# A change to a kernel

A Trainium2 kernel in raw Bass. Each change is traced through the code before it is run; then its result is given, and at the end why.

## The inputs

From the reference program:

~~~python
D_MODEL = 1024
BATCH = 1
SEQ = 256
DEPTH = 2
Q_BLOCK = 128
A_HEADS = 4
A_DH = 64
A_DV = 2 * A_DH
B_HEADS = 8
B_DH = 64
B_PATTERNS = ((128, 1), (512, 4), (2048, 16))
C_HEADS = 8
C_Q_RANK = 384
C_KV_RANK = 256
C_NOPE = 64
C_ROPE = 32
C_DV = 64
ROPE_THETA = 10000.0
N_BRANCHES = 3
BRANCH_WIDTH = A_HEADS * A_DV
MEM_TOKENS = 256
X_HEADS = 4
X_DH = 64
N_GROUPS = 4
EXPERTS_PER_GROUP = 8
N_EXPERTS = N_GROUPS * EXPERTS_PER_GROUP
TOP_K = 2
D_EXPERT = 512
EXPERT_BLOCK = 128
NORM_EPS = 1e-6
COL_SIZES = (A_HEADS * 2 * A_DH, A_HEADS * 2 * A_DH, A_HEADS * A_DV,
             B_HEADS * B_DH, B_HEADS * B_DH, B_HEADS * B_DH,
             C_Q_RANK, C_KV_RANK, C_ROPE, N_BRANCHES * D_MODEL)
IN_COLS = sum(COL_SIZES)
kernel_name = 'hybrid_gated_encoder_block'
_drawn_inputs = setup_inputs
def setup_inputs(seed: int = 0) -> dict:
    key = jax.random.key(seed)
    ks = jax.random.split(key, 32)
    f32 = jnp.float32
    def nrm(k, shape, scale):
        return jax.random.normal(k, shape, f32) * scale
    def gain(k, shape):
        return 1.0 + 0.05 * jax.random.normal(k, shape, f32)
    L, D = DEPTH, D_MODEL
    return {
        'x': nrm(ks[0], (BATCH, SEQ, D), 1.0),
        'mem': nrm(ks[1], (BATCH, MEM_TOKENS, D), 1.0),
        'positions': jnp.broadcast_to(jnp.arange(SEQ, dtype=jnp.int32), (BATCH, SEQ)),
        'mix_norm_g': gain(ks[2], (L, D)),
        'w_in': nrm(ks[3], (L, D, IN_COLS), D ** -0.5),
        'diff_lambda': nrm(ks[4], (L, 4, A_DH), 0.1),
        'diff_subln_g': gain(ks[5], (L, A_DV)),
        'mla_q_norm_g': gain(ks[6], (L, C_Q_RANK)),
        'w_uq': nrm(ks[7], (L, C_Q_RANK, C_HEADS * (C_NOPE + C_ROPE)), C_Q_RANK ** -0.5),
        'mla_kv_norm_g': gain(ks[8], (L, C_KV_RANK)),
        'w_ukv': nrm(ks[9], (L, C_KV_RANK, C_HEADS * (C_NOPE + C_DV)), C_KV_RANK ** -0.5),
        'w_branch': nrm(ks[10], (L, N_BRANCHES, BRANCH_WIDTH, D), BRANCH_WIDTH ** -0.5),
        'w_out': nrm(ks[11], (L, D, D), D ** -0.5),
        'cross_norm_g': gain(ks[12], (L, D)),
        'mem_norm_g': gain(ks[13], (L, D)),
        'w_xq': nrm(ks[14], (L, D, X_HEADS * X_DH), D ** -0.5),
        'w_xkv': nrm(ks[15], (L, D, 2 * X_HEADS * X_DH), D ** -0.5),
        'w_xo': nrm(ks[16], (L, X_HEADS * X_DH, D), (X_HEADS * X_DH) ** -0.5),
        'ffn_norm_g': gain(ks[17], (L, D)),
        'w_group': nrm(ks[18], (L, D, N_GROUPS), D ** -0.5),
        'b_group': nrm(ks[19], (L, N_GROUPS), 0.01),
        'w_router': nrm(ks[20], (L, D, N_EXPERTS), D ** -0.5),
        'b_router': nrm(ks[21], (L, N_EXPERTS), 0.01),
        'w1': nrm(ks[22], (L, N_EXPERTS, D, D_EXPERT), D ** -0.5),
        'w3': nrm(ks[23], (L, N_EXPERTS, D, D_EXPERT), D ** -0.5),
        'w2': nrm(ks[24], (L, N_EXPERTS, D_EXPERT, D), D_EXPERT ** -0.5),
        'final_norm_g': gain(ks[25], (D,)),
    }
def setup_inputs(seed=0):
    import zlib
    import numpy as np
    out = dict(_drawn_inputs(seed))
    spreads = {}
    factors = {'mla_q_norm_g': 3.007, 'mla_kv_norm_g': 2.775, 'cross_norm_g': 3.116, 'b_router': 2.749}
    for name, (base, spread) in spreads.items():
        noise = np.random.default_rng([zlib.crc32(name.encode()), seed]).standard_normal(out[name].shape)
        drawn = base * np.exp(spread * noise) if base else spread * noise
        out[name] = __import__('jax').numpy.asarray(drawn.astype(out[name].dtype))
    for name, factor in factors.items():
        out[name] = (out[name] * factor).astype(out[name].dtype)
    return out
~~~

## The kernel

This version passes the check below. Parts that the changes do not touch are left out, as marked.

~~~python
import math
from contextlib import ExitStack
import concourse.bass as bass
from concourse import mybir
F32 = mybir.dt.float32
I32 = mybir.dt.int32
U32 = mybir.dt.uint32
ALU = mybir.AluOpType
ACT = mybir.ActivationFunctionType
AX_X = mybir.AxisListType.X
P = 128
DEPTH, D, SEQ = 2, 1024, 256
KD = D // P
TT = SEQ // P
A_HEADS, A_DH, A_DV = 4, 64, 128
B_HEADS, B_DH = 8, 64
B_PATTERNS = ((128, 1), (512, 4), (2048, 16))
C_HEADS, C_NOPE, C_ROPE, C_DV = 8, 64, 32, 64
C_Q_RANK, C_KV_RANK = 384, 256
C_DH = C_NOPE + C_ROPE
ROPE_THETA = 10000.0
X_HEADS, X_DH = 4, 64
N_BRANCHES, WIDTH = 3, 512
N_GROUPS, PER_GROUP, N_EXPERTS, D_EXPERT = 4, 8, 32, 512
EPS = 1e-6
TWO_PI = (6.28125, 0.0019350051879882812, 3.0199159795e-07)
NORM_BANKS = (3, 4, 6, 7)
SUM_BANKS = (0, 1, 2, 5)
CROSS_BANKS = (0, 1, 3, 4)
END_BANKS = (5, 2, 0, 1)
ROW_BANKS = (5, 1)
TURN_BANKS = {(1, 0): ((3, 0), (4, 0), (6, 0), (7, 0)), (1, 1): ((0, 0), (2, 0), (0, 2), (2, 2)),
              (2, 0): ((6, 0), (7, 0), (0, 0), (5, 0)), (2, 1): ((1, 0), (7, 2), (0, 2), (5, 2))}
SETUP_ANGLES = 24
ROUTE_STEPS = 24
GROUP_COLS = 8
ROOT_STEPS, HALF_ROOT_STEPS = 10, 12
ROOT_START = 0x5F3759DF
FAR = -1e30
RING = 12
SLOT = 2048
CAP = 32
QUAD = 4
QUADS = N_EXPERTS // QUAD
PASSES = SEQ // CAP
NPB = 3
ROWS_IN, ROWS_OUT = SLOT // D_EXPERT, SLOT // D
CHECK = 4
MEM_SQUARES, MEM_ROOT, MEM_TURN, MEM_KEYS, MEM_VALUES = 2, 3, 5, 6, 7
OFF_AQ, OFF_AK, OFF_AV = 0, 512, 1024
OFF_BQ, OFF_BK, OFF_BV = 1536, 2048, 2560
OFF_CQ, OFF_CKR, OFF_GATE = 3072, 3712, 3744
C_ID, C_BEFORE, C_ONES, C_IOTA, C_GID, C_INV, C_LAM = 0, 128, 256, 384, 417, 449, 450
C_STRIP = 456
STRIP = SEQ + P
C_TURN = C_STRIP + B_HEADS * STRIP
N_CONST = C_TURN + 3 * P
def slopes(n):
    return [2.0 ** (-8.0 * i / n) for i in range(1, n + 1)]
def lam_init(layer):
    return 0.8 - 0.6 * math.exp(-0.3 * layer)
def shape_constants():
    import numpy as np
    c = np.zeros((P, N_CONST), np.float32)
    r = np.arange(P)
    c[:, C_ID:C_ID + P] = r[:, None] == r[None, :]
    c[:, C_BEFORE:C_BEFORE + P] = r[:, None] < r[None, :]
    c[:, C_ONES:C_ONES + P] = 1.0
    half, e = C_ROPE // 2, r % C_ROPE
    same = e[:, None] == e[None, :]
    swap = 1.0 * (e[:, None] == e[None, :] - half) - 1.0 * (e[:, None] == e[None, :] + half)
    strip = r[:, None] // C_ROPE == r[None, :] // C_ROPE
    c[:, C_TURN:] = np.concatenate([same, swap, swap * strip], axis=1)
    c[:, C_IOTA:C_IOTA + N_EXPERTS + 1] = np.arange(N_EXPERTS + 1)
    c[:, C_GID:C_GID + N_EXPERTS] = np.arange(N_EXPERTS) // PER_GROUP
    inv = np.float32(ROPE_THETA) ** (-np.arange(0, C_ROPE, 2, dtype=np.float32) / np.float32(C_ROPE))
    c[:, C_INV] = np.concatenate([inv, inv])[e]
    for layer in range(DEPTH):
        c[:, C_LAM + layer] = lam_init(layer)
        c[:, C_LAM + DEPTH + layer] = 1.0 - lam_init(layer)
    dist = np.abs(np.arange(STRIP)[None, :] - P - r[:, None])
    times = sum((dist % dil == 0) & (dist <= win // (2 * dil) * dil) for win, dil in B_PATTERNS)
    many = np.where(times > 0, np.log(np.maximum(times, 1)), FAR)
    for h, s in enumerate(slopes(B_HEADS)):
        c[:, C_STRIP + h * STRIP:C_STRIP + (h + 1) * STRIP] = many - s * dist
# ... lines 86 to 91 stand in the diff
EARLY_DOUBLES = ("aq", "ak", "av", "bq", "bk", "bv")
AQ, AK, AV, BQ, BK, BV = range(6)
GATES = [(_pair, _n) for _pair in range(4) for _n in range(N_BRANCHES)]
GATE_DOUBLES = [(2 * _i, 2 * _i + 1) for _i in range(6)]
T_BRANCH = {}
def gate_col(g):
    return OFF_GATE + GATES[g][1] * D + GATES[g][0] * 256
def add_double(low, high):
    DOUBLES.append(len(TURNS))
    TURNS.extend([("in", low), ("in", high), ("sums", 0), ("sums", 1)])
def add_gates(n):
    add_double(*[gate_col(g) for g in GATE_DOUBLES[n]])
def add_branches(pair):
    for n in range(N_BRANCHES):
        T_BRANCH[pair, n] = len(TURNS) + n // 2
    TURNS.extend([("branch01", pair), ("branch2", pair)])
for _at in (OFF_AQ, OFF_AK, OFF_AV, OFF_BQ, OFF_BK):
    add_double(_at, _at + 256)
T_C = len(TURNS)
TURNS += [("in", OFF_CQ), ("in", OFF_CQ + 256), ("in_last", 3584)]
add_double(OFF_BV, OFF_BV + 256)
T_UQ = len(TURNS)
TURNS += [("uq", 0), ("uq", 384), ("ukv", 0)]
add_gates(0)
add_gates(1)
add_branches(0)
add_gates(2)
add_branches(1)
add_gates(3)
add_gates(4)
add_branches(2)
add_gates(5)
add_branches(3)
ND = len(DOUBLES)
NE = len(EARLY_DOUBLES)
DOUBLE_BANKS = [(0, 2, 1), (5, 3, 5), (2, 4, 2), (6, 7, 6), (0, 1, 0), (1, 0, 1),
                (0, 1, 0), (1, 0, 1), (5, 6, 5), (2, 3, 2), (4, 5, 4), (7, 2, 7)]
# ... lines 129 to 139 stand in the diff
TURNS += [("out", (_half, _kg)) for _half in range(2) for _kg in range(2)]
EXTRA = 10
AHEAD = [KD + i for i in range(7)] + [2 * KD, 2 * KD + 1, KD - 1]
AGAIN, AGAIN_AT = [KD - 2, KD - 1], [4, 5]
EMPTY = -(len(TURNS) - EXTRA - len(AGAIN)) % RING
Q_BASE = len(TURNS) - EXTRA - len(AGAIN)
PER_QUAD = 2 * KD + 2 * (D_EXPERT // P)
PER_LAYER = Q_BASE + QUADS * PER_QUAD + EMPTY
assert PER_QUAD % RING == 0 and PER_LAYER % RING == 0
CUT = len(TURNS) + RING
CUT_COLS = ((0, 512, 1), (512, 1024, 2), (1024, 2048, QUAD))
JOBS = [(n, T_C + i, 1, e) for i, (n, e) in enumerate([("c0", "dve"), ("c1", "dve"), ("c2", "dve")])]
JOBS += [("kr", None, 0, "dve"), ("cs", None, 0, "act"),
         ("cq0", T_UQ, 0, "act"), ("cqr", T_UQ, 1, "act"), ("cq1", T_UQ + 1, 1, "act"),
         ("ck0", T_UQ + 2, 0, "act"), ("cr", None, 0, "dve"), ("ck1", T_UQ + 2, 0, "dve"),
         ("as0", None, 0, "act"), ("as1", None, 0, "act"),
         ("cv0", T_UQ + 2, 0, "dve"), ("cv1", T_UQ + 2, 1, "dve")]
JOB_NAMES = [j[0] for j in JOBS]
FILL = {4: ["c0"], 6: ["c1"], 7: ["c2"], 8: ["kr", "cs"], 12: ["cq0"], 13: ["cqr", "cq1"], 14: ["ck0", "cr"],
        15: ["ck1", "as0", "as1"], 16: ["cv0"], 17: ["cv1"]}
HALF_FILL = {3: "c0", 5: "c1"}
assert JOB_NAMES == [n for i in sorted(FILL) for n in FILL[i]]
A0, B0, C0, X0, NI = 0, 8, 16, 24, 28
PRODUCED = X0 // 2 + NI - X0
OUTS = 14
SQUARES, SQUARES_AT = 12, {1: 0, 2: 4, 3: 8}
TURNED, TURNED_AT = 12, (0, 4, 8)
COPIES, COPIES_AT, COPIES_DVE = 10, (0, 2, 6), 8
END_ROOT_STEPS = 6
ROOTS = 4 * HALF_ROOT_STEPS + 2 * END_ROOT_STEPS
ROOTS_AT = {n: 2 * (n - 1) * HALF_ROOT_STEPS for n in (1, 2, 3)}
def unit(i):
    return divmod(i, 2) if i < X0 else (X0 // 2 + (i - X0) % 2, (i - X0) // 2)
LAG_T, LAG_PV, LAG_OUT = 2, 3, 4
def count_before(kind, n):
    return sum(kind(j) for j in JOBS[:n + 1])
def bass_hybrid_encoder(nc, x_in, mem_in, pos_in, mix_norm_g, w_in, diff_lambda, diff_subln_g, mla_q_norm_g,
                        w_uq, mla_kv_norm_g, w_ukv, w_branch, w_out, cross_norm_g, mem_norm_g, w_xq, w_xkv,
                        w_xo, ffn_norm_g, w_group, b_group, w_router, b_router, w1, w3, w2, final_norm_g,
                        consts, out):
    ctx = ExitStack()
    with ctx:
        def sb(name, shape, dt=F32):
            return ctx.enter_context(nc.sbuf_tensor(name, shape, dt))
        def sem(name):
            return ctx.enter_context(nc.semaphore(name))
        ring = sb("ring", [P, RING, SLOT])
        con = sb("con", [P, C_STRIP])
        shared = sb("shared", [P, B_HEADS * STRIP + 5 * SEQ])
        strips = shared[:, 0:B_HEADS * STRIP]
        cT = shared[:, B_HEADS * STRIP:].rearrange("p (c n) -> p c n", n=SEQ)
        x = sb("x", [P, TT, D])
        h = sb("h", [P, TT, D])
        hT = sb("hT", [P, KD, SEQ])
        gain = sb("gain", [P, D])
        q0 = sb("q0", [P, KD, SEQ])
        k0 = sb("k0", [P, 4, 2 * SEQ])
        v0 = sb("v0", [P, TT, 512])
        q1 = sb("q1", [P, 4, SEQ])
        k1 = sb("k1", [P, 4, 2 * SEQ])
        v1 = sb("v1", [P, TT, 512])
        kx_wide = sb("kx_wide", [P, 2, 4 * SEQ])
        kx = kx_wide[:, 0, 0:2 * SEQ].rearrange("p (a n) -> p a n", a=2)
        ka, kb = (k[:, 0:2, :].rearrange("p a (b n) -> p (a b) n", n=SEQ) for k in (k0, k1))
        vx = sb("vx", [P, TT, 256])
        prob = sb("prob", [P, NPB, 2, SEQ])
        probT = sb("probT", [P, 2, 2, TT, P])
        oa = sb("oa", [P, 4, SEQ])
        wide = kx_wide[:, 1, :].rearrange("p (a n) -> p a n", a=4)
        dist = sb("dist", [P, TT, SEQ])
        ropes = sb("ropes", [P, 2, SEQ])
        small = sb("small", [P, 64])
        flag = sb("flag", [P, 1], I32)
        gcol = sb("gcol", [P, DEPTH, 6])
        xcol = sb("xcol", [P, 2, KD])
        mcol = sb("mcol", [P, KD])
        mixcol = small[:, 28:28 + KD]
        lamt = sb("lamt", [P, DEPTH])
        stat = sb("stat", [P, 16])
        root = sb("root", [P, 2 * TT, 5])
# ... lines 220 to 226 left out
        before = con[:, C_BEFORE:C_BEFORE + P]
# ... lines 228 to 368 left out
        def double_out(n):
            if n in (AV, BV):
# ... lines 371 to 380 left out
        def double_bank(n, part):
            b = DOUBLE_BANKS[n][{"p1": 0, "p2": 0, "p6": 1, "p7": 1, "p4": 1, "q5": 2, "q3": 2}[part]]
            return bank[b][:, 0:SEQ].rearrange("p (c n) -> p c n", n=P)
        def double_spare(n):
            a = cT[:, 4, :] if n == NE else k1[:, 3, 0:SEQ] if n == BV else wide[:, 2 + n % 2, :]
# ... lines 386 to 674 left out
        def _(act):
# ... lines 676 to 749 left out
            def copy_double(l, n, parts=PARTS):
                c11, c21, c12, c22 = double_out(n)
                s = double_scale(n)
                for part in parts_of(n):
                    if part not in parts or part not in copies_of(n):
                        continue
                    wait_double_made(act, l, n, part)
                    b = double_bank(n, part)
                    if part == "p1":
                        last = nc.scalar.activation(c21, b, ACT.Copy, scale=s)
                    elif part == "p6":
                        last = nc.scalar.activation(c12, b, ACT.Copy, scale=-s)
                    elif part == "p2":
                        last = nc.scalar.activation(c11, b, ACT.Tanh if n >= NE else ACT.Copy, scale=s)
                    elif part == "p7":
                        last = nc.scalar.activation(c22, b, ACT.Copy, scale=-s)
                    else:
                        if l * ND + n >= 2:
                            act.wait_ge(double_joined, (l * ND + n - 2) * DOUBLE_JOINED + 3)
                        if n == NE + 1:
                            act.wait_ge(ca_normed, l * 6 + 6)
                        last = nc.scalar.activation(double_spare(n), b, ACT.Copy, scale=s)
                    last.then_inc(double_copied, 1)
# ... lines 773 to 800 left out
                nc.scalar.activation(yexp[:, 0:512], bank[6][:, :], ACT.Copy).then_inc(S["y_act"], 1)
            def load_mem():
                for t in range(TT):
                    act.dma_start(memx[:, t, :], mem_in[0, t * P:(t + 1) * P, :]).then_inc(mem_tile_in[t], 16)
            load_mem()
            act.dma_start(wxk, w_xkv[0, :, 0:256].rearrange("(k p) n -> p k n", p=P)).then_inc(first_wxk_in, 16)
            act.dma_start(x[:, :, :], x_in[0].rearrange("(t p) n -> p t n", p=P)).then_inc(x_in_s, 16)
            act.wait_ge(setup_pool, 1)
            nc.scalar.activation(small[:, 63:64], stat[:, 8:9], ACT.Square)
            mem_squares(0)
            mem_copies(0)
            first_squares()
            mem_row(0)
            for l in range(DEPTH):
                copy_hT(l)
                copy_double(l, 0)
                copy_double(l, 1)
                if l == 0:
                    act.wait_ge(setup_dve, SETUP_ANGLES)
                    nc.scalar.activation(ropes[:, 0, :], angles[:, 0, :], ACT.Sin)
                    nc.scalar.activation(ropes[:, 1, :], angles[:, 1, :], ACT.Sin)
                    nc.scalar.activation(small[:, 4:8], small[:, 0:4], ACT.Exp).then_inc(setup_act, 1)
                copy_double(l, 2)
                copy_double(l, 3)
                def exps(i):
                    pb, m = i % NPB, mx[:, i % NPB, :]
                    act.wait_ge(maxed, l * NI + (i + 1))
                    plain = i >= C0
                    t = unit(i)[1]
                    if X0 <= i:
                        act.wait_ge(root_step, root_done(l, 1, t))
                    if i >= NPB:
                        act.wait_ge(probs_turned, l * NI + (i - NPB + 1))
                    for j in range(2):
                        src = score_banks(i)[:, j, :] if plain else prob[:, pb, j, :]
                        last = nc.scalar.activation(prob[:, pb, j, :], src, ACT.Exp, bias=m[:, j:j + 1],
                                                    scale=rstd(t) if i >= X0 else 1.0, accum_out=sm[:, pb, j:j + 1])
                    last.then_inc(exped, 1)
                def copy_probsT(i):
                    act.wait_ge(probs_turned, l * NI + (i + 1))
                    u, b = unit(i)
                    n = 1 if i < B0 else 2
                    src = turn_bank(i)[:, 0:n * 256].rearrange("p (j c n) -> p j c n", c=TT, n=P)
                    if i < X0:
                        if i == 2:
                            wait_gain_used(act, l)
                        if u >= 2:
                            act.wait_ge(pv_done, l * PRODUCED + (u - 1))
                        dst = unit_probsT(u)[:, 0:n, :, b * P:(b + 1) * P]
                    else:
                        act.wait_ge(pv_done, l * PRODUCED + (X0 // 2 - 1 if i < X0 + 2 else X0 // 2 + i - X0 - 1))
                        dst = probT[:, i % 2, :, :, :]
                    nc.scalar.activation(dst, src, ACT.Copy).then_inc(probsT_copied, 1)
                for i in range(X0 + LAG_OUT):
                    if LAG_T <= i < X0 + LAG_T:
                        copy_probsT(i - LAG_T)
                    if i == 8:
                        wait_copied(act, l, "c2")
                        nc.scalar.activation(c_squares[2], cT[:, 4, :], ACT.Square).then_inc(ca_squared, 1)
                    if i < X0:
                        exps(i)
                    if i == 5:
                        wait_copied(act, l, "c0")
                        nc.scalar.activation(c_squares[0], cT[:, 0:2, :], ACT.Square).then_inc(ca_squared, 1)
                    if i == 7:
                        wait_copied(act, l, "c1")
                        nc.scalar.activation(c_squares[1], cT[:, 2:4, :], ACT.Square).then_inc(ca_squared, 1)
                    if i == 12:
                        act.wait_ge(out_copied, l * OUTS + 4)
                        act.wait_ge(ca_normed, l * 6 + 5)
                        nc.scalar.activation(wide[:, :, :], oa[:, :, :], ACT.Square).then_inc(ca_squared, 1)
                    for name in FILL.get(i, []):
                        if JOBS[JOB_NAMES.index(name)][3] == "act" and name != "cs":
                            if name == "cq0":
                                wait_copied(act, l, "cs")
                            job(l, name)
                    if i == 15:
                        wait_copied(act, l, "as1")
                        nc.scalar.activation(wide[:, :, :], wide[:, :, :], ACT.Exp, scale=-0.5).then_inc(ca_rstd, 1)
                    if i == 9:
                        copy_double(l, BV, ("p1",))
                        wait_double_joined(act, l, BK)
                        job(l, "cs")
                    elif i in PIECES:
                        copy_double(l, *PIECES[i])
                    if i == 24:
                        tanh_double(l, NE)
                tanh_double(l, NE + 1)
                copy_double(l, NE + 2)
                tanh_double(l, NE + 2)
                copy_double(l, NE + 3)
                copy_double(l, NE + 4, PARTS[:3])
                tanh_double(l, NE + 3)
                copy_double(l, NE + 4, PARTS[3:])
                tanh_double(l, NE + 4)
                copy_double(l, NE + 5)
                tanh_double(l, NE + 5)
                act.wait_ge(xcol_in, 48 + l * 32)
                def cross_queries(t):
                    act.wait_ge(xq_made, l * 2 + (t + 1))
                    nc.scalar.activation(q1[:, 0:2, t * P:(t + 1) * P], banks[:, t:2 * t + 2:t + 1, 0:P],
                                         ACT.Copy, scale=X_DH ** -0.5).then_inc(qx_copied, 1)
                half_squares(l, 1, 0, 0, h[:, 0, 0:512])
                half_squares(l, 1, 0, 1, h[:, 0, 512:1024])
                half_copies(l, 1, 0, 0)
                half_copies(l, 1, 0, 1)
                half_squares(l, 1, 1, 0, h[:, 1, 0:512])
                cross_queries(0)
                exps(X0)
                half_copies(l, 1, 1, 0)
                exps(X0 + 1)
                half_squares(l, 1, 1, 1, h[:, 1, 512:1024])
                half_copies(l, 1, 1, 1)
                copy_probsT(X0)
                cross_queries(1)
                copy_probsT(X0 + 1)
                exps(X0 + 2)
                exps(X0 + 3)
                copy_probsT(X0 + 2)
                copy_probsT(X0 + 3)
                act.wait_ge(hT_dve, l * COPIES_DVE + COPIES_AT[2])
                half_squares(l, 2, 0, 0, v0[:, 0, :])
                half_squares(l, 2, 0, 1, v0[:, 1, :])
                half_copies(l, 2, 0, 0)
                half_copies(l, 2, 0, 1)
                act.wait_ge(squared, l * SQUARES + SQUARES_AT[2] + 2)
                half_squares(l, 2, 1, 0, v0[:, 0, :])
                half_copies(l, 2, 1, 0)
                half_squares(l, 2, 1, 1, v0[:, 1, :])
                half_copies(l, 2, 1, 1)
                for t in range(TT):
                    act.wait_ge(gained, l * 4 + (2 * t + 2))
                    act.wait_ge(root_step, root_done(l, 2, t))
                    nc.scalar.activation(h[:, t, :], h[:, t, :], ACT.Copy, scale=rstd(t)).then_inc(h_made, 1)
                act.wait_ge(route_ask, l + 1)
                for t in range(TT):
                    nc.scalar.activation(small[:, 16 + 4 * t:20 + 4 * t], logit[:, t, 0:N_GROUPS], ACT.Exp,
                                         bias=small[:, 10 + t:11 + t], accum_out=small[:, 24 + 2 * t:25 + 2 * t])
                    nc.scalar.activation(small[:, 25 + 2 * t:26 + 2 * t], top[:, t, 2, 1:2], ACT.Exp,
                                         bias=small[:, 12 + t:13 + t]).then_inc(route_exp, 1)
                S = main_r
                first = bank[0][:, :].rearrange("p (c n) -> p c n", c=4)
                act.wait_ge(first_gathered, l + 1)
                nc.scalar.activation(xt[:, 0:2, :], bank[5][:, 0:2 * P].rearrange("p (c n) -> p c n", c=2), ACT.Copy).then_inc(first_xt, 1)
                act.wait_ge(S["gathered"], l * (2 * QUADS) + 1)
                nc.scalar.activation(xt[:, 2:4, :], first[:, 2:4, :], ACT.Copy).then_inc(S["xt_act"], 1)
                for q in range(QUADS):
                    if q == 1 and l < DEPTH - 1:
                        act.wait_ge(slot_free, done_at(l, 0, 2 * KD - 1))
                        load_mem()
                    if q == MEM_SQUARES and l < DEPTH - 1:
                        mem_squares(l + 1)
                    if q == MEM_TURN and l < DEPTH - 1:
                        mem_copies(l + 1)
                    if q == MEM_KEYS and l < DEPTH - 1:
                        mem_row(l + 1)
                    if q == CHECK:
                        act.wait_ge(placed, l + 1)
                        plain(act)
                        over = act.value_load(flag[0:1, 0:1], min_val=0, max_val=1)
                        with act.If(over > 0):
                            with act.Fori(0, PASSES - 1) as p:
                                with act.Fori(0, QUADS) as mq:
                                    rd = act.snap(more) + p * QUADS + mq
                                    experts_round(more_r, lambda e: e.wait_ge(more_free, rd * PER_QUAD + (RING + KD)),
                                                  rd, False, True)
# ... lines 967 to 992 left out
        def _(dve):
# ... lines 994 to 1210 left out
            def join_double(l, n):
# ... lines 1212 to 1214 left out
                wait_double_copied(dve, l, n, "p6")
                nc.vector.tensor_tensor(c12, c12, c21, ALU.subtract).then_inc(double_joined, 1)
                wait_double_copied(dve, l, n, "p7")
                nc.vector.tensor_tensor(c22, c22, c21, ALU.subtract).then_inc(double_joined, 1)
                wait_double_copied(dve, l, n, "q5")
                dve.wait_ge(double_joined, done + 2)
                nc.vector.tensor_tensor(c22, c22, double_spare(n), ALU.add).then_inc(double_joined, 1)
                wait_double_made(dve, l, n, "p4")
                nc.vector.scalar_tensor_tensor(c21, double_bank(n, "p4"), s, c21, ALU.mult, ALU.add).then_inc(double_joined, 1)
                wait_double_made(dve, l, n, "q3")
                nc.vector.scalar_tensor_tensor(c12, double_bank(n, "q3"), s, c12, ALU.mult, ALU.add).then_inc(double_joined, 1)
# ... lines 1226 to 1350 left out
            for l in range(DEPTH):
# ... lines 1352 to 1370 left out
                for i in range(X0 + LAG_OUT + 1):
                    if i == 3:
                        join_double(l, BK)
                    if i == 12:
                        join_double(l, BV)
# ... lines 1376 to 1395 left out
                    if i in (1, 4, 5, 6):
                        sum_double(l, BV, (max(i - 3, 0),))
# ... lines 1398 to 1608 left out
        def _(pe):
# ... lines 1610 to 1651 left out
            def job(l, name, first=True, rest=True):
                n = JOB_NAMES.index(name)
                turn, frees = JOBS[n][1:3]
                if first:
                    if n < 2:
                        wait_double_joined(pe, l, BK)
                    elif name in ("cq0", "cqr"):
                        wait_double_joined(pe, l, BV)
# ... lines 1660 to 1729 left out
            def double(l, n, parts=PARTS):
# ... lines 1731 to 1734 left out
                by_token = n in (AV, BV)
# ... lines 1736 to 1755 left out
                for part in parts_of(n):
                    if part not in parts:
                        continue
                    if part == "p1":
# ... lines 1760 to 1763 left out
                    elif part == "p6":
# ... lines 1765 to 1768 left out
                    elif part == "p2":
                        wait_double_copied(pe, l, n, "p1")
                        last = product(bank[a], low[:, 4:8, :], a12, False)
                    elif part == "p7":
                        wait_double_copied(pe, l, n, "p6")
# ... lines 1774 to 1776 left out
                    elif part == "q5":
                        if c == a:
                            wait_double_copied(pe, l, n, "p2")
# ... lines 1780 to 1784 left out
                    elif part == "p4":
                        wait_double_copied(pe, l, n, "p7")
                        wait_sum(4)
                        last = product(bank[b], sums2[:, 4:8, :], a22, False)
                    else:
                        wait_double_copied(pe, l, n, "q5")
# ... lines 1791 to 1797 left out
            def wait_bank_free(l, n, b):
# ... lines 1799 to 1802 left out
                elif n == BV:
# ... lines 1804 to 1908 left out
            def products(l, u):
                pe.wait_ge(probsT_copied, l * NI + (2 * u + 2))
                if 2 * u == B0:
                    wait_double_joined(pe, l, BV)
# ... lines 1913 to 2294 left out
~~~

## The check

Each version is built for the chip and then run in the instruction-level simulator with its race detector on. The run must end, and the outputs must be finite and agree with the reference within bounds. A version can fail by a data race, a semaphore race, a deadlock, NaN or inf, wrong values, a read of memory that it has not written, or a refusal by the build. The simulator fills memory that was never written with NaN and refuses most reads of bytes that still belong to an earlier tile.

## Change 1, to the kernel above

~~~diff
--- before.py
+++ after.py
@@ -86,6 +86,7 @@
     return c
 SIDE_A, SIDE_B, SUM_LOW, SUM_HIGH = range(4)
 PARTS = ("p1", "p6", "p2", "p7", "q5", "p4", "q3")
+PARTS_BV = ("p1", "p2", "p6", "q5", "p7", "p4", "q3")
 FIRST_PARTS = ("p1", "q5", "p6", "p2", "p7", "q3", "p4")
 DOUBLE_MADE, DOUBLE_COPIED, DOUBLE_JOINED = 6, 5, 5
 TURNS, DOUBLES = [], []
@@ -129,11 +130,11 @@
 BRANCH_BANK = {(0, 0): 2, (0, 1): 3, (0, 2): 4, (1, 0): 7, (1, 1): 0, (1, 2): 1,
                (2, 0): 6, (2, 1): 0, (2, 2): 1, (3, 0): 3, (3, 1): 4, (3, 2): 5}
 PIECES = {0: (BK, ("p1", "p6", "p2")), 1: (BK, ("p7", "q5")), 2: (BK, ("p4", "q3")),
-          9: (BV, ("p1",)), 10: (BV, ("p6", "p2", "p7")), 11: (BV, ("q5", "p4", "q3")),
+          9: (BV, ("p1", "p2")), 10: (BV, ("p6", "q5", "p7")), 11: (BV, ("p4", "q3")),
           18: (NE, ("p1",)), 19: (NE, ("p6", "p2")), 20: (NE, ("p7", "q5")), 21: (NE, ("p4", "q3")),
           22: (NE + 1, ("p1", "p6")), 23: (NE + 1, ("p2", "p7")), 24: (NE + 1, ("q5", "p4")), 25: (NE + 1, ("q3",))}
 def parts_of(n):
-    return PARTS if n else FIRST_PARTS
+    return PARTS_BV if n == BV else PARTS if n else FIRST_PARTS
 def copies_of(n):
     return [part for part in parts_of(n) if part not in ("q3", "p4")]
 T_OUT = len(TURNS)
~~~

### Trace

1. The diff, hunk by hunk.
   - Hunk 1 adds `PARTS_BV = ("p1", "p2", "p6", "q5", "p7", "p4", "q3")`. It is a Python tuple and touches no memory.
   - Hunk 2, `PIECES`: entry 9 for BV grows from `("p1",)` to `("p1", "p2")`. Entry 10 becomes `("p6", "q5", "p7")` and entry 11 `("p4", "q3")`.
   - Hunk 2, `parts_of`: BV gets the new order. This also changes `copies_of(BV)`, and so the order of work on `double_made` and `double_copied`.
   - `DOUBLE_BANKS[5] = (1, 0, 1)`, so p1, p2, q5 and q3 use bank 1, while p6, p7 and p4 use bank 0.

2. Names. `parts_of` uses `BV` and `PARTS_BV` only when called, and both are module names set earlier. `PARTS_BV` holds the same seven parts as `PARTS`. `copies_of(BV)` becomes p1, p2, p6, q5, p7: five copies, matching `DOUBLE_COPIED` = 5.

3. Bank reuse in the new order, taken as intended.
   - p2 into bank 1 follows `wait_double_copied(pe, l, n, "p1")`.
   - q5 into bank 1 has `if c == a: wait_double_copied(pe, l, n, "p2")`, and c == a == 1.
   - p7 into bank 0 waits for "p6", p4 waits for "p7", and q3 waits for "q5".

   If all five copies are issued, each overwrite follows a copy of the earlier contents.

4. Does ScalarE issue all five? Its loop has two paths: `if i == 9: copy_double(l, BV, ("p1",))`, then the BK join wait and `job(l, "cs")`; and `elif i in PIECES: copy_double(l, *PIECES[i])`. At i = 9 the first branch wins, so `PIECES[9]` is never consulted there. The literal `("p1",)` is unchanged by the diff.

5. Run by hand for ScalarE on BV.
   - i = 9: only p1 passes `part not in parts`, so one copy is issued.
   - i = 10: `PIECES[10]` gives p6, q5 and p7, so three copies are issued.
   - i = 11: p4 and q3 are not in `copies_of`, so there are none.
   - i = 12 to 17 are not keys of `PIECES`, and 18 already belongs to NE.

   The p2 copy is in no call. Before the change it came at i = 10. The total is four increments of `double_copied` instead of five, and `c11` of BV is never written by `nc.scalar.activation(c11, b, ...)`.

6. Counts in layer 0. Doubles 0 to 4 give 5 * 5 = 25. The body of `wait_double_copied` is left out; a target by position in `copies_of`, which the five-per-double constant suggests, gives p1 26, p2 27, p6 28, q5 29, p7 30. ScalarE's real increments are p1 → 26, p6 → 27, q5 → 28, p7 → 29.

7. TensorE against those counts. Its call for i = 9 is in left-out lines; `PIECES[9]` there would issue p1 and p2.
   - p2 waits for 26 and proceeds; p6 goes to bank 0.
   - q5 wants 27, which the p6 copy supplies. The uncopied p2 product in bank 1 is then overwritten.
   - p7 wants 28, and the q5 copy supplies it after the p6 copy on ScalarE's FIFO queue.
   - p4 wants 30. The semaphore stands at 29, so TensorE stops.

8. Could a later copy supply the thirtieth increment? The next is NE's p1 at i = 18, behind `wait_double_made(act, l, n, part)`. That product comes from TensorE, which is held at BV's p4. VectorE at i = 12 runs `join_double(l, BV)`: its p6 wait is met at 28, but its p7 wait needs 30 and stops too. No other printed line increments `double_copied`.

9. Does a race come earlier? Is the q5 write to bank 1 concurrent with a ScalarE read of that bank? The count of 27 arrives when the p6 copy from bank 0 completes, with the p1 read of bank 1 earlier in the same queue. The next ScalarE access to bank 1 is the q5 copy, behind its made wait. p7 into bank 0 starts after 28, past the p6 copy. VectorE's first subtract follows p6's write of `c12`. These close. One engine makes the increments in order, so a shifted count is not met by rival increments.

10. Does the finding depend on the hidden TensorE lines? If that engine also had a literal p1 at i = 9, p2 would never be made and the made count would fall short too. ScalarE would still be one copy short, so that variant stalls as well.

11. Weighing. The missing p2 copy is certain on every schedule, and the shortage stops TensorE and VectorE before the stale `c11` can reach an output as a wrong value. The q5 overwrite of uncopied p2 data is real but comes to nothing before the stop. The forecast is a hang in layer 0 at BV's p4 and p7 waits.

Verdict before the run: it deadlocks (chance of passing: 3 in 100).

### Result

The version deadlocked.

~~~text
DeadlockException: Deadlock detected!
simulate(): machine quiescent with 6 timeline(s) still parked — deadlock:
  Core 0: ACT waits for PE, PE waits for ACT.
  The program has branches, so an instruction said to be still to come may never run.
  Core 0: ACT is stuck at I-1840 (EventSemaphore, just before kernel.py:854): probs_turned (Sem180) is 10 and must be >= 11. PE I-6230 (Matmult, kernel.py:1908) would add 1, but comes 16 instructions after I-6210, where PE is stuck; 45 more instructions would add to it.
  Core 0: PE is stuck at I-6210 (EventSemaphore, just before kernel.py:1741): double_copied (Sem166) is 29 and must be >= 30. ACT I-1907 (Activation, kernel.py:760) would add 1, but comes 47 instructions after I-1840, where ACT is stuck; 88 more instructions would add to it.
  Core 0: PL is stuck at I-1589 (EventSemaphore, just before kernel.py:633): ca_normed (Sem171) is 5 and must be >= 6. DVE I-3471 (TensorScalarPtr, kernel.py:1421) would add 1, but comes 65 instructions after I-3362, where DVE is stuck; 6 more instructions would add to it.
  Core 0: SP is stuck at I-107 (DMACopy, kernel.py:505): slot_free (Sem112) is 35 and must be >= 36. PE I-6221 (Matmult, kernel.py:1741) would add 4, but comes 9 instructions after I-6210, where PE is stuck; 151 more instructions would add to it.
  Core 0: DVE is stuck at I-3362 (TensorTensor, kernel.py:1219): double_copied (Sem166) is 29 and must be >= 30. ACT I-1907 (Activation, kernel.py:760) would add 1, but comes 47 instructions after I-1840, where ACT is stuck; 88 more instructions would add to it.
~~~

## Trying a fix

Steps 5 to 8 found it: `double_copied` stays at 29 of 30, holding PE and DVE; ACT then stops at `probs_turned` 10 of 11. The special case at `i == 9` must issue what `PIECES[9]` names, since the missing copy belongs there, in the changed order.

~~~diff
--- before.py
+++ after.py
@@ -880,5 +880,5 @@
                         nc.scalar.activation(wide[:, :, :], wide[:, :, :], ACT.Exp, scale=-0.5).then_inc(ca_rstd, 1)
                     if i == 9:
-                        copy_double(l, BV, ("p1",))
+                        copy_double(l, *PIECES[9])
                         wait_double_joined(act, l, BK)
                         job(l, "cs")
~~~

ScalarE now copies p1 and p2 at i = 9 and p6, q5 and p7 at i = 10, so the fifth increment reaches 30 and every target matches its own copy. Bank 1 is copied before q5 overwrites it. The remaining risk is left-out code: p2 writes `c11` one step earlier, and the made counts of p4 and q3, or a reader of `c11`, may still rest on the old order. The run got past the other parts, which favours a pass. Chance of passing: 85 in 100.

The patched version passed the check.

The run confirms that the added p2 copy ends the deadlock and that the earlier write of `c11` brings no race or wrong value; the patched version was not run on a chip. The failed run had not got past all the other parts, as the try says: TensorE stopped before BV's p4, so p4 and q3 in the new order were first run with the patch. It cures the fault: ScalarE issues five BV copies, in the order of `PARTS_BV`. The printed lines show no part of the change given up and no second ScalarE literal of this kind.

## Why change 1 failed

The deciding rule is that a branch taken before a table lookup hides the table's entry: `if i == 9` comes before `elif i in PIECES`, so moving a part into entry 9 removes it from ScalarE's work. In the kernel before the change the literal matched the table's p1, and entry 10 held p2, so all five copies were issued.

A chip would hang too: the code's counts make the cycle, and the Trainium skill (The Big Picture) says engines synchronize only through semaphores.

The trace in hindsight. The trace's forecast of a deadlock was right. Step 5 decided it by listing ScalarE's BV copies trip by trip; step 4 found the reason. Step 6 inferred the targets from a body left out; the message bears out the 30 for p7, the only one of them that it shows. Step 7's halt at p4 fits the message. Step 8 names the wait at `i = 18` but not the earlier one where ScalarE really parks, in `copy_probsT(10)` at `i == 12`. Step 10 rests on left-out TensorE lines; its variant was not run. The second fault in step 7, q5 overwriting an uncopied p2 product, is absent from the patched version, where the p2 copy comes before p6 and supplies the count that q5 waits for.

To carry over. When a schedule table is edited, check each engine's loop for an earlier branch that shadows the edited entry. Then count the increments that engine really issues against the per-unit constant that the waits use.
